# A change to a kernel

A Trainium2 kernel in Tile. Each change is traced through the code before it is run; then its result is given, and at the end why.

## The inputs

From the reference program:

~~~python
D_MODEL = 1024
BATCH = 1
SEQ = 1024
DEPTH = 1
CHUNK = 64
Q_BLOCK = 128
POOL_WINDOWS = (2, 4, 8, 16)
N_POOL_GROUPS = len(POOL_WINDOWS)
POOL_GROUP_DIM = D_MODEL // 8
POOL_DIM = N_POOL_GROUPS * POOL_GROUP_DIM
N_HEADS = 8
HEAD_DIM = D_MODEL // 16
V_HEAD_DIM = 2 * HEAD_DIM
QK_DIM = N_HEADS * 2 * HEAD_DIM
V_DIM = N_HEADS * V_HEAD_DIM
IN_DIM = POOL_DIM + 2 * QK_DIM + V_DIM
D_FF = 4 * D_MODEL
N_BRANCHES = 2
EPS = 1e-6
kernel_name = "hybrid_pool_diffattn_gated_encoder"
_drawn_inputs = setup_inputs
def setup_inputs(seed: int = 0) -> dict:
    key = jax.random.key(seed)
    ks = jax.random.split(key, 20)
    f32 = jnp.float32
    def nrm(k, shape, fan_in):
        return jax.random.normal(k, shape, f32) * (fan_in ** -0.5)
    def gain(k, shape):
        return 1.0 + 0.05 * jax.random.normal(k, shape, f32)
    return {
        "x": jax.random.normal(ks[0], (BATCH, SEQ, D_MODEL), f32),
        "g_mix": gain(ks[1], (DEPTH, D_MODEL)),
        "w_in": nrm(ks[2], (DEPTH, D_MODEL, IN_DIM), D_MODEL),
        "w_pool_grp": nrm(ks[3], (DEPTH, N_POOL_GROUPS, POOL_GROUP_DIM, POOL_GROUP_DIM), POOL_GROUP_DIM),
        "pool_scale": gain(ks[4], (DEPTH, POOL_DIM)),
        "g_q": gain(ks[5], (DEPTH, HEAD_DIM)),
        "g_k": gain(ks[6], (DEPTH, HEAD_DIM)),
        "lambda_qk": 0.1 * jax.random.normal(ks[7], (DEPTH, 4, HEAD_DIM), f32),
        "g_sub": gain(ks[8], (DEPTH, V_HEAD_DIM)),
        "w_branch_pool": nrm(ks[9], (DEPTH, POOL_DIM, D_MODEL), POOL_DIM),
        "w_branch_attn": nrm(ks[10], (DEPTH, V_DIM, D_MODEL), V_DIM),
        "w_gate": nrm(ks[11], (DEPTH, D_MODEL, N_BRANCHES * D_MODEL), D_MODEL),
        "b_gate": 0.01 * jax.random.normal(ks[12], (DEPTH, N_BRANCHES * D_MODEL), f32),
        "w_out": nrm(ks[13], (DEPTH, D_MODEL, D_MODEL), D_MODEL),
        "g_ffn": gain(ks[14], (DEPTH, D_MODEL)),
        "w_up": nrm(ks[15], (DEPTH, D_MODEL, D_FF), D_MODEL),
        "w_down": nrm(ks[16], (DEPTH, D_FF, D_MODEL), D_FF),
    }
def setup_inputs(seed=0):
    import zlib
    import numpy as np
    out = dict(_drawn_inputs(seed))
    spreads = {}
    factors = {'pool_scale': 2.671, 'g_q': 2.828, 'g_k': 2.782, 'g_sub': 2.739, 'b_gate': 8.0}
    for name, (base, spread) in spreads.items():
        noise = np.random.default_rng([zlib.crc32(name.encode()), seed]).standard_normal(out[name].shape)
        drawn = base * np.exp(spread * noise) if base else spread * noise
        out[name] = __import__('jax').numpy.asarray(drawn.astype(out[name].dtype))
    for name, factor in factors.items():
        out[name] = (out[name] * factor).astype(out[name].dtype)
    return out
~~~

## The kernel

This version passes the check below. Parts that the changes do not touch are left out, as marked.

~~~python
from contextlib import ExitStack, contextmanager, nullcontext
import concourse.bass as bass
import concourse.tile as tile
from concourse import mybir
from concourse.masks import make_identity
from concourse._compat import with_exitstack
F32 = mybir.dt.float32
F32R = mybir.dt.float32r
I32 = mybir.dt.int32
AF = mybir.ActivationFunctionType
ALU = mybir.AluOpType
AX = mybir.AxisListType
PSUM = bass.MemoryType.PSUM
DRAM = bass.MemoryType.DRAM
P = 128
S = 1024
D = 1024
NT = S // P
NK = D // P
# ... lines 20 to 23 left out
EPS = 1e-6
MASKED = 1.0e30
BIG = 3.0e38
LAMBDA_INIT = 0.2
N_U, N_W, N_RAW, N_V = 11, 8, 2, 6
N_FW, N_FR, N_FO = 4, 2, 2
N_Q, N_QN = 2, 3
N_Z, N_S, N_T, N_F = 2, 2, 2, 1
N_YU = 5
N_QKVW = 8 * H
NX = [-9, -9, -9, -9, 2, 2, 3, 3]
LX = [-2, -2, -2, -2, 0, 0, 1, 1]
FU = 170
N_W1, N_W2 = 9, 16
POOL_W = (3,)
# ... lines 39 to 51 stand in the diff
}
O_TAIL = "a0 70 n0 71 n1 72 n2 40 s0 n3 73 41 s1 42 t0 s2 43 t1 s3"
A_ROOM = {"1": 1, "2": 0, "6": 1, "5": 0, "3": 1, "7": 0, "4": 1}
N_OP, N_E1, N_E2, N_R1, N_R2 = 8, 11, 6, 4, 3
@with_exitstack
def encoder_kernel(
    ctx: ExitStack,
    tc: tile.TileContext,
    x: bass.AP,
    g_mix: bass.AP,
    w_in: bass.AP,
# ... lines 63 to 77 left out
):
    nc = tc.nc
    x, out = x[0], out[0]
    w_in, w_gate, w_out = w_in[0], w_gate[0], w_out[0]
# ... lines 82 to 84 left out
    dram = ctx.enter_context(tc.tile_pool(name="dram", bufs=1, space=DRAM))
    ops = ctx.enter_context(ExitStack())
    wpool = ops.enter_context(tc.tile_pool(name="wpool", bufs=1))
# ... lines 88 to 90 left out
    fwpool = mix.enter_context(tc.tile_pool(name="fwpool", bufs=N_FW))
# ... lines 92 to 94 left out
    fq = attn.enter_context(tc.tile_pool(name="fq", bufs=1))
    up = attn.enter_context(tc.tile_pool(name="up", bufs=N_U))
    ps_z = mix.enter_context(tc.tile_pool(name="ps_z", bufs=N_Z, space=PSUM))
    ps_f = mix.enter_context(tc.tile_pool(name="ps_f", bufs=N_F, space=PSUM))
    def pad(pool_, n):
        pool_.tile([P, n], F32, tag=f"pad{n}", name=f"pad{n}")
    pad(fq, 32)
    hcount = [0]
    def htile(shape, dt, name, th):
        if th == 0:
            hcount[0] += 1
        return (hp1 if th else hp0[(hcount[0] - 1) // 4 % 2]).tile(shape, dt, tag="H", name=name)
    def ut(shape, dt, name):
        return up.tile(shape, dt, tag="U", name=name)
    def raw(shape, name):
        return rpool.tile(shape, F32, tag="raw", name=name)
    def f(ap):
        return ap.bitcast(F32)
    def split(hi, lo, src, lo_eng=None):
        made = nc.scalar.copy(hi, src)
        (lo_eng or nc.vector).tensor_tensor(lo, src, f(hi), op=ALU.subtract)
        return made
    def mm3(ps, lhs_hi, lhs_lo, rhs_hi, rhs_lo, first, last, more=False):
        kw = {"skip_group_check": True} if more else {}
        nc.tensor.matmul(ps, lhs_hi, rhs_hi, start=first, stop=False, **kw)
        nc.tensor.matmul(ps, lhs_hi, rhs_lo, start=False, stop=False, **kw)
        return nc.tensor.matmul(ps, lhs_lo, rhs_hi, start=False, stop=last, **kw)
    wcount = [0]
    def wt(shape, name, dt=F32R):
        wcount[0] += 1
        if wcount[0] > N_QKVW and (wcount[0] - N_QKVW - 1) % (N_W + N_FW) >= N_W:
            return fw_tile(shape, name, dt)
        return w_tile(shape, name, (wcount[0] - 1 - (N_QKVW if wcount[0] > N_QKVW else 0)) % (N_W if wcount[0] <= N_QKVW else N_W + N_FW) // 4 % 2, dt)
    def w_tile(shape, name, i, dt=F32R):
        return wpool.tile(shape, dt, tag=f"W{int(i)}", name=name, bufs=N_W // 2)
    fwcount, fw_all = [0], [True]
    def fw_tile(shape, name, dt=F32R):
        n = fwcount[0]
        fwcount[0] += 1
        return fwpool.tile(shape, dt, tag="fT" if fw_all[0] and n // 2 % 2 else "fw", name=name, bufs=N_FW // 2)
    def fo_tile(name):
        return fp.tile([P, 528], F32, tag="fo", name=name, bufs=N_FO)
    def fr_tile(shape, name):
        return fp.tile(shape, F32, tag="fr", name=name, bufs=N_FR)
    def fu_tile(name):
        return fq.tile([P, S], F32, tag="fu", name=name)
    def load_cols(src, c0, name, nk=NK):
        rw = raw([P, nk, P], f"r{name}")
        nc.sync.dma_start(rw, src[0 : nk * P, c0 : c0 + P].rearrange("(kk p) c -> p kk c", p=P))
        ws = []
        for j in range(0, nk, 4):
            w = wt([P, 2, 4, P], f"w{name}_{j}")
            split(w[:, 0], w[:, 1], rw[:, j : j + 4, :], nc.gpsimd)
            ws.append(w)
        return ws
    def load_cols2(src, c0, name):
        rw = raw([P, 4, 2 * P], f"r{name}")
        nc.sync.dma_start(rw, src[0 : 4 * P, c0 : c0 + 2 * P].rearrange("(kk p) c -> p kk c", p=P))
        ws = []
        for j in range(2):
            w = wt([P, 2, 4, P], f"w{name}_{j}")
            split(w[:, 0], w[:, 1], rw[:, :, j * P : (j + 1) * P], nc.gpsimd)
            ws.append([w])
        return ws
    loads = {}
    def load_rows(src, r0, c0, name, tile_fn):
        rw = raw([P, 2, 512], f"r{name}")
        loads[name[:2]] = nc.sync.dma_start(rw, src[r0 : r0 + 2 * P, c0 : c0 + 512].rearrange("(kk p) c -> p kk c", p=P))
        ws = []
        for j in range(2):
            w = tile_fn([P, 2, 512], f"w{name}_{j}")
            split(w[:, 0], w[:, 1], rw[:, j, :], nc.gpsimd)
            ws.append(w)
        return ws
    def proj_T(ps, ws, rhs, th, nk=NK):
        for k in range(nk):
            w = ws[k // 4]
            r_hi, r_lo = rhs(k, th)
            mm3(ps, w[:, 0, k % 4, :], w[:, 1, k % 4, :], r_hi, r_lo, k == 0, k == nk - 1)
        return ps
    def load_split(src, r0, name, tile_fn, scale=None):
        rw = raw([P, S], f"r{name}") if scale is None else wt([P, S], f"r{name}", F32)
        nc.sync.dma_start(rw, src[r0 : r0 + P, :])
        if scale is not None:
            rbs, row = scale
            n = S // len(rbs)
            for i, rb in enumerate(rbs):
                js = slice(i * n, (i + 1) * n)
                nc.sync.dma_start(rb, row[js].partition_broadcast(P))
                nc.vector.scalar_tensor_tensor(rw[:, js], rw[:, js], gs, rb, op0=ALU.mult, op1=ALU.mult)
        ts = []
        for th in range(2):
            t = tile_fn([P, 2, 512], F32R, f"{name}_{th}", th)
            split(t[:, 0, :], t[:, 1, :], rw[:, th * 512 : (th + 1) * 512])
            ts.append(t)
        return ts
    def gate(gts, c):
        for gt, c0, c1 in gts:
            for th in range(c0 // 512, c1 // 512):
                nc.sync.dma_start(gt[:, th * 512 - c0 : th * 512 - c0 + 512], gd[c % NK][th if c < NK else 3 - th])
            nc.scalar.activation(gt, gt, AF.Sigmoid, bias=cols[:, c : c + 1], scale=1.0 if c < NK else -1.0)
    def whole(g):
        return [(g, 0, S)], [g[:, 0:512], g[:, 512:S]]
    def pair(t):
        return t[:, 0, :], t[:, 1, :]
    def branch_pool(d, ws, ps_fn):
        m = htile([P, S], F32, f"mp{d}", 1)
        for th in range(2):
            ps = proj_T(ps_fn(f"bp{d}_{th}"), ws, lambda k, th: pair(ypT[k][th]), th, nk=4)
            nc.scalar.copy(m[:, th * 512 : (th + 1) * 512], ps)
        mp.append(m)
# ... lines 206 to 218 left out
    g_cols = const.tile([P, NK], F32, name="g_cols")
    y_dram = dram.tile([D, S], F32, name="y_dram")
    r_dram = dram.tile([H, S], F32, name="r_dram")
    p_dram = dram.tile([POOLD, S], F32, name="p_dram")
    gd = [dram.tile([4, P, 512], F32, name=f"gd{c}") for c in range(NK)]
    gw_sum = {i: dram.tile([S // 2, D], F32, name=f"gw_sum{i}") for i in "1234"}
    h_dram = [[dram.tile([S // 2, 512], F32, name=f"h_dram{i}{j}") for j in range(2)] for i in range(2)]
    t2_dram = dram.tile([S // 2, 512], F32, name="t2_dram")
    yd = dram.tile([S, D], F32, name="yd")
    marks = {}
    def rsq(dst, ss, n, c):
        nc.vector.tensor_scalar(dst, ss, c, EPS, op0=ALU.mult, op1=ALU.add)
        marks["POOL"] = nc.gpsimd.tensor_tensor(dst, dst, mhalf[:, :n], op=ALU.pow).ins
    def norm_transpose(xt, gb, t, dst, hn, small, banks):
        th, c0 = t // 4, (t % 4) * P
# ... lines 234 to 237 left out
        for j in range(2):
            js = slice(j * 512, (j + 1) * 512)
            nc.vector.scalar_tensor_tensor(hn[:, js], xt[:, js], rs, gb[:, js], op0=ALU.mult, op1=ALU.mult)
            trp, trtag = banks[j % len(banks)]
            ps = trp.tile([P, 512], F32, tag=trtag, name=f"hps{t}_{j}")
            for i in range(4):
                k = 4 * j + i
                nc.tensor.transpose(ps[:, i * P : (i + 1) * P], hn[:, k * P : (k + 1) * P], identf)
            for i in range(2):
                kp = 2 * j + i
                src = ps[:, i * 256 : (i + 1) * 256].rearrange("p (a b) -> p a b", a=2)
                h_hi[t] = split(dst[kp, th, 0][:, :, c0 : c0 + P], dst[kp, th, 1][:, :, c0 : c0 + P], src)
    h_hi = {}
    def alloc_T(tile_fn, prefix, th):
        return {
            (kp, th, hl): tile_fn([P, 2, 512], F32R, f"{prefix}{kp}_{th}_{hl}", th)
# ... lines 254 to 270 stand in the diff
        pool, tag = (ps_f, "f") if nb[0] % 3 == 0 else (ps_z, "z")
        return pool.tile([P, 512], F32, tag=tag, name=name)
    def fill_bank(name):
        return ps_f.tile([P, 512], F32, tag="f", name=name)
    def fill_proj(ws, th, name, bank_fn=fill_bank):
        ps = bank_fn(name)
        for k in range(NK):
            w = ws[k // 4]
            mm3(
                ps, w[:, 0, k % 4, :], w[:, 1, k % 4, :],
# ... lines 281 to 293 stand in the diff
            nc.scalar.copy(u[:, th * 512 : (th + 1) * 512], ps)
            n0 = 16 * th
            src = u[:, 512 * th - n0 : 512 * (th + 1)]
            n = 512 + n0
            cur, sh = src, 1
            while sh < win:
                nxt = fo_tile(f"sum{g}_{th}_{sh}")
                nc.gpsimd.tensor_copy(nxt[:, 0:sh], cur[:, 0:sh])
                nc.vector.tensor_tensor(nxt[:, sh:n], cur[:, sh:n], cur[:, 0 : n - sh], op=ALU.add)
                cur = nxt
                sh *= 2
            e = 0
            if th == 0:
                e = win - 1
                nc.vector.tensor_tensor(cur[:, 0:e], cur[:, 0:e], inv[:, 0:e], op=ALU.mult)
                nc.vector.tensor_tensor(cur[:, 0:e], cur[:, 0:e], src[:, 0:e], op=ALU.subtract)
            e += n0
            nc.vector.scalar_tensor_tensor(
                cur[:, e:n], cur[:, e:n], 1.0 / win, src[:, e:n], op0=ALU.mult, op1=ALU.subtract
# ... lines 313 to 318 stand in the diff
            yp = fo_tile(f"yps{g}_{th}")
            nc.scalar.activation(yp[:, 0:512], ps, AF.Copy, scale=cols[:, 16 + g : 17 + g])
            nc.scalar.dma_start(p_dram[g * P : (g + 1) * P, th * 512 : (th + 1) * 512], yp[:, 0:512])
    def gate_sums(what):
        def wq(i, j):
            return w_gate[j * 512 : (j + 1) * 512, i * D : (i + 1) * D]
        n = int(what[1])
        if what[0] in "hi":
            kp, th = n // 2, n % 2
            dst = h_dram[kp // 2][th][kp % 2 * 256 : kp % 2 * 256 + 256, :].rearrange("(i p) c -> p i c", p=P)
            if what[0] == "i":
                with tc.issue_after(marks["POOL"]):
                    nc.gpsimd.dma_start(dst, f(hT[kp, th, 1]), accum_op=ALU.add)
# ... lines 332 to 373 stand in the diff
            "5": (gw_sum["1"], 0, c0), "6": (gw_sum["2"], 0, c0), "7": (gw_sum["3"], 0, c0),
# ... lines 375 to 430 stand in the diff
        ps_o = ph.enter_context(tc.tile_pool(name="ps_o", bufs=1, space=PSUM))
        ps_t = ph.enter_context(tc.tile_pool(name="ps_t", bufs=N_T, space=PSUM))
        def s1(shape, dt, name, tag, bufs=1):
            return sp.tile(shape, dt, tag=tag, name=name, bufs=bufs)
        xs = {}
        queued = {}
        in_turn = [True]
        @contextmanager
        def behind():
            with ExitStack() as stack:
                for ins in queued.values():
                    stack.enter_context(tc.issue_after(ins))
                yield
        def q(make, *args, **kw):
            if not in_turn[0]:
                return make(*args, **kw)
            with behind():
                done = make(*args, **kw)
            queued[done.ins.engine] = done.ins
            return done
        def utf(shape, name):
            return ut(shape, F32, name)
        def kv_tiles(h):
            K = [ut([P, 2, 512], F32R, f"K{h}_{i}") for i in range(2)]
            V = [ut([P, 4, 2, P], F32R, f"V{h}_{i}") for i in range(2)]
            KV[h] = (K, V)
        def load_x(t):
            xs[t] = htile([P, D], F32, f"x{t}", 1) if t < 2 else ut([P, D], F32, f"x{t}")
# ... lines 459 to 461 left out
        w_qkv = w_in[:, POOLD:].rearrange("(kk p) (s c) -> p kk s c", p=P, s=3)
        Wh = {}
        raws = {}
        def load_w(h, kp, raw_fn=raw):
            rw = raw_fn([P, 2, 384], f"rqkv{h}_{kp}")
            for i in range(2):
                q(
                    nc.sync.dma_start, rw[:, i, :].rearrange("p (s c) -> p s c", s=3),
                    w_qkv[:, 2 * kp + i, :, h * P : (h + 1) * P],
                )
            raws[h, kp] = rw
        def hn_tile(t):
            if t == 0:
                return htile([P, D], F32, "hn0", 1)
            return fu_tile(f"hn{t}") if FU >> t & 1 else ut([P, D], F32, f"hn{t}")
        def norm_x(t):
            if t % 4 == 0:
                hT.update(alloc_T(htile, "hT", t // 4))
            norm_transpose(xs.pop(t), gmb, t, hT, hn_tile(t), sp, [(ps_t, "tr"), (ps_s, "sc")])
        def split_w(h, kp, eng):
            rw = raws.pop((h, kp))
            for i in range(2):
                w = wt([P, 2, 384], f"wqkv{h}_{2 * kp + i}")
                split(w[:, 0, :], w[:, 1, :], rw[:, i, :], eng)
                Wh.setdefault(h, []).append(w)
        KV = {}
        hT = {}
# ... lines 489 to 496 left out
        def early(shape, name):
            return htile(shape, F32, name, 1)
        g_rows = early([NK, P], "g_rows")
# ... lines 500 to 513 left out
        hT.update(alloc_T(htile, "hT", 0))
        gmb = ut([P, D], F32, "gmb")
# ... lines 516 to 524 left out
        def scale(t):
            xt, hn, ss, s1_, rs = row[t]
            if t < 2:
                q(
                    dve.tensor_tensor_reduce, out=hn[:, 512:D], in0=xt[:, 512:D], in1=xt[:, 512:D],
                    scale=1.0, scalar=D * EPS, op0=ALU.mult, op1=ALU.add, accum_out=s1_,
# ... lines 531 to 533 left out
                q(dve.tensor_scalar, rs, s1_, ss, 1.0 / D, op0=ALU.add, op1=ALU.mult)
            else:
                q(dve.tensor_scalar, rs, ss, 1.0 / D, EPS, op0=ALU.mult, op1=ALU.add)
            if t == 0:
                q(dve.tensor_tensor, hn[:, 0:512], xt[:, 0:512], gmb[:, 0:512], op=ALU.mult)
            q(pol.tensor_tensor, rs, rs, mhalf[:, 0:1], op=ALU.pow)
        def scale_1():
            xt, hn, ss, s1_, rs = row[1]
            q(dve.tensor_scalar, rs, s1_, ss, 1.0 / D, op0=ALU.add, op1=ALU.mult)
            q(pol.tensor_tensor, rs, rs, mhalf[:, 0:1], op=ALU.pow)
        def turn(t, j):
            xt, hn, ss, s1_, rs = row[t]
            js = halves[j]
# ... lines 547 to 557 left out
        def split_h(t, kp, ps):
            src = ps[:, kp % 2 * 256 : (kp % 2 + 1) * 256].rearrange("p (a b) -> p a b", a=2)
            hi, lo = (hT[kp, 0, hl][:, :, t * P : (t + 1) * P] for hl in range(2))
            h_hi[t] = q(act.copy, hi, src)
            q(dve.tensor_tensor, lo, src, f(hi), op=ALU.subtract)
        def split_k(k, hi=True):
# ... lines 564 to 585 left out
        h0 = [turn(0, j) for j in range(2)]
# ... lines 587 to 599 left out
        h1 = [turn(1, 0)]
# ... lines 601 to 612 left out
        h2 = [turn(2, j) for j in range(2)]
# ... lines 614 to 618 left out
        rows = sp.tile([32, P], F32, name="rows")
# ... lines 620 to 641 left out
        def small_params():
            nc.vector.tensor_tensor(lp, lqk[:, 0:4:2, :], lqk[:, 1:4:2, :], op=ALU.mult)
            nc.vector.tensor_reduce(ls, lp, axis=AX.X, op=ALU.add)
            nc.scalar.activation(ls, ls, AF.Exp)
            nc.vector.scalar_tensor_tensor(
                nlam, ls[:, 1:2], -LAMBDA_INIT, ls[:, 0:1], op0=ALU.add, op1=ALU.subtract
# ... lines 648 to 650 left out
        nlam = sp.tile([P, 1], F32, name="nlam")
# ... lines 652 to 658 left out
        def head_start(h):
            kv_tiles(h)
            Zs[h] = sp.tile([P, 2, NT], F32, tag="Z", name=f"Z{h}", bufs=2)
# ... lines 662 to 665 left out
        def stage_qkv(h, t):
            th, c0 = t // 4, (t % 4) * P
            z = ps_z.tile([P, 512], F32, tag="z", name=f"z{h}_{t}")
            st[h, t] = {"z": z}
            for k in range(NK):
                l_hi = hT[k // 2, th, 0][:, k % 2, c0 : c0 + P]
                l_lo = hT[k // 2, th, 1][:, k % 2, c0 : c0 + P]
                w = Wh[h][k]
                mm3(z[:, 0:384], l_hi, l_lo, w[:, 0, :], w[:, 1, :], k == 0, k == NK - 1)
                yield
        def stage_prep(h, t):
# ... lines 677 to 680 left out
            nc.scalar.activation(
                sq[:, :, 0:HD], z[:, 0:256].rearrange("p (a b) -> p a b", a=4), AF.Square, scale=HD ** -0.5
            )
            nc.vector.tensor_reduce(ms, sq, axis=AX.X, op=ALU.add)
            marks["POOL"] = nc.gpsimd.tensor_tensor(ms, ms, mhalf[:, 0:4], op=ALU.pow).ins
            split(V[th][:, t % 4, 0, :], V[th][:, t % 4, 1, :], z[:, 256:384])
            qn = s1([P, 4, HD], F32, f"qn{h}_{t}", "qn", N_QN)
            nc.vector.tensor_tensor(
# ... lines 689 to 691 left out
                op=ALU.mult,
            )
            st[h, t] = {"qn": qn}
            yield
        def stage_qkT(h, t):
            th, c0 = t // 4, (t % 4) * P
            if t == 0:
                nc.gpsimd.tensor_scalar(gghs[h], gcol, -(2.0 ** (h + 1)), None, op0=ALU.mult)
# ... lines 700 to 710 left out
            c1 = c0 + 2 * P
            for m in range(2):
                own, other = halves[m], halves[1 - m]
                q, k = tr[own, 0 : 2 * P], tr[own, 2 * P : 4 * P]
                k_hi, q_hi = K[own, m, c0:c1], Q[own, m, 0, :]
                g = gghs[h][own]
                nc.scalar.activation(k_hi, k, AF.Copy, scale=g)
                nc.vector.scalar_tensor_tensor(K[other, m, c0:c1], k, g, f(k_hi), op0=ALU.mult, op1=ALU.subtract)
                nc.scalar.copy(q_hi, q)
                nc.vector.tensor_tensor(Q[other, m, 0, :], q, f(q_hi), op=ALU.subtract)
                nc.vector.tensor_tensor(Q[own, m, 1, :], q, f(q_hi), op=ALU.subtract)
                nc.scalar.copy(Q[other, m, 1, :], q)
            for j in range(2):
                st[h, t + j]["Q"] = Q[:, :, :, j * P : (j + 1) * P]
            yield
        def stage_scores(h, t):
            K, Q = KV[h][0], st[h, t]["Q"]
            n = (t + 1) * P
            if t < 4:
                sb = ut([P, 2, 512], F32, f"s{h}_{t}")
                s = [sb[:, 0, :], sb[:, 1, :]]
            else:
                s = [ut([P, S], F32, f"s{h}_{t}_{i}") for i in range(2)]
            nm = sp.tile([P, 2, 2], F32, tag="nm", name=f"nm{h}_{t}", bufs=3)
            Z = Zs[h]
            o0 = S - P - P * t
            for i in range(2):
                last = None
                for c in range(0, n, 512):
# ... lines 740 to 742 left out
                    dst = sc[:, 0:w]
                    if w == P:
                        rhs = rhs.unsqueeze(1).broadcast_to([P, 2, P])
                        dst = sc[:, 0 : 2 * P].rearrange("p (a b) -> p a b", a=2)
                    nc.tensor.matmul(dst, Q[:, i, 0, :], rhs, start=True, stop=False)
                    nc.tensor.matmul(dst, Q[:, i, 1, :], rhs, start=False, stop=True)
                    acc = nm[:, i, c // 512 : c // 512 + 1]
                    nc.vector.tensor_tensor_reduce(
                        out=s[i][:, c : c + w], in0=sc[:, 0:w], in1=dist[:, o0 + c : o0 + c + w],
                        scale=2.0 ** -(h + 1), scalar=BIG if last is None else last,
                        op0=ALU.add, op1=ALU.min, accum_out=acc,
                    )
# ... lines 755 to 768 stand in the diff
            if (h, t) == (H - 1, NT - 1):
                nc.vector.tensor_scalar(zero, Z[:, 1, t : t + 1], 0.0, None, op0=ALU.mult)
            st[h, t]["a"] = s[0]
            yield
        def new_AT(h, p):
            views, groups = {}, []
            for j in range(0, 2 * p + 2, 4):
                if 2 * p + 2 - j >= 4:
                    hi = ut([P, 4, 256], F32R, f"AT{h}_{p}_{j}h")
                    lo = ut([P, 4, 256], F32R, f"AT{h}_{p}_{j}l")
                else:
                    b = ut([P, 2, 2, 256], F32R, f"AT{h}_{p}_{j}")
                    hi, lo = b[:, 0], b[:, 1]
                groups.append((hi, lo))
                for i in range(min(4, 2 * p + 2 - j)):
                    views[j + i] = (hi[:, i, :], lo[:, i, :])
            for v in views[2 * p + 1]:
                nc.gpsimd.memset(f(v[:, 0:P]), 0.0)
            ATs[h, p] = (views, groups)
        def stage_aT(h, t):
# ... lines 789 to 791 left out
            groups = ATs[h, p][1]
            a = st[h, t]["a"]
            for j in range((t + 4) // 4):
# ... lines 795 to 801 left out
                hi, lo = groups[j]
                split(hi[:, 0:nb, qc : qc + P], lo[:, 0:nb, qc : qc + P], src)
                if j == (t + 4) // 4 - 1:
                    del st[h, t]
                yield
        def stage_pv(h, p):
            V, views = KV[h][1], ATs.pop((h, p))[0]
            po = ps_o.tile([P, 512], F32, tag="o", name=f"po{h}_{p}")
            nkt = 2 * p + 2
            for kt in range(nkt):
                v = V[kt // 4]
                mm3(
# ... lines 814 to 816 left out
                if kt % 2 and kt < nkt - 1:
                    yield
# ... lines 819 to 821 left out
            nc.scalar.copy(oS, po[:, 0:256])
# ... lines 823 to 826 left out
            split(oqs[:, 0, :], oqs[:, 1, :], oq)
            st[h, p, "o"] = (po, oq, oqs)
            yield
        def stage_ssq(h, p):
            po, oq, oqs = st.pop((h, p, "o"))
            nc.tensor.matmul(po[:, 256:512], ones, oqs[:, 0, :], start=True, stop=False)
            nc.tensor.matmul(po[:, 256:512], ones, oqs[:, 1, :], start=False, stop=True)
            for i in range(2):
                nc.vector.tensor_tensor_reduce(
                    out=oq[:, i * P : (i + 1) * P], in0=po[:, 256 + i * P : 256 + (i + 1) * P], in1=identf,
                    scale=1.0, scalar=0.0, op0=ALU.mult, op1=ALU.add,
                    accum_out=SS[h][:, 2 * p + i : 2 * p + i + 1],
                )
            yield
        def stage_norm(h):
# ... lines 842 to 844 left out
            nc.vector.tensor_tensor(r, SS[h], rz, op=ALU.mult)
            nc.vector.tensor_tensor(r, r, rz, op=ALU.mult)
            nc.vector.tensor_scalar(r, r, 1.0 / P, EPS, op0=ALU.mult, op1=ALU.add)
            nc.gpsimd.tensor_tensor(r, r, mhalf, op=ALU.pow)
            nc.gpsimd.tensor_tensor(r, r, rz, op=ALU.mult)
            tr = ps_t.tile([P, 512], F32, tag="tr", name=f"trr{h}")
            nc.tensor.transpose(tr[0:NT, 0:P], r, identf)
            rT = sp.tile([NT, P], F32, tag="rT", name=f"rT{h}")
            nc.scalar.copy(rT, tr[0:NT, 0:P])
            nc.scalar.dma_start(r_dram[h].rearrange("(t q) -> t q", q=P), rT)
            yield
# ... lines 856 to 859 left out
        def stage(w, g):
            h, t = divmod(g, NT)
            if w == "A":
                if t == 0:
                    head_start(h)
                yield from stage_qkv(h, t)
            elif w == "B":
                yield from stage_prep(h, t)
            elif w == "C" and t % 2:
                yield from stage_qkT(h, t - 1)
            elif w == "D":
                yield from stage_scores(h, t)
            elif w == "E":
                yield from stage_aT(h, t)
            elif w == "F" and t % 2:
                yield from stage_pv(h, t // 2)
            elif w == "H" and t % 2:
                yield from stage_ssq(h, t // 2)
            elif w == "R" and t == NT - 1:
                yield from stage_norm(h)
            elif w == "W" and t == 0 and h:
# ... lines 881 to 886 stand in the diff
                if LX[t] == g:
                    load_x(t)
            for t in range(1, NT):
                if NX[t] == g:
                    with tc.issue_after(h_hi[t - 2].ins) if t < 6 else nullcontext():
                        norm_x(t)
            if g == G_DIST:
                with behind():
                    distances()
            if g == G_COLS:
# ... lines 897 to 902 stand in the diff
                    i = g - tok[1]
                    gens[tok] = stage(tok[0], i) if 0 <= i < N else iter(())
                next(gens[tok], None)
            for gen in gens.values():
                for _ in gen:
                    pass
            while made < F_UNITS and made < (g - F_FROM) * F_PACE:
                made += next(units)
# ... lines 911 to 916 stand in the diff
        eng.tensor_tensor(out_, a, b, op=ALU.subtract)
    dve, pool = nc.vector, nc.gpsimd
    vpool = attn.enter_context(tc.tile_pool(name="vpool", bufs=N_V))
    pb = mix.enter_context(tc.tile_pool(name="pb", bufs=5, space=PSUM))
    nbank = [0]
    def vt(shape, dt, name):
        return vpool.tile(shape, dt, tag="V", name=name)
    def bank(name):
        nbank[0] += 1
        i = nbank[0] % 8
        if 1 <= i <= 3:
            return (ps_f if i == 3 else ps_z).tile([P, 512], F32, tag="f" if i == 3 else "z", name=name)
        return pb.tile([P, 512], F32, tag="b", name=name)
    def ypt_tile(shape, dt, name, th):
        return htile(shape, dt, name, 0)
    def yt_tile(d):
        fn = ut if d < N_YU else vt
        return lambda shape, dt, name, th: fn(shape, dt, name)
    def tmp(name):
        nbank[1] += 1
        return fr_tile([P, 512], name) if nbank[1] % 4 in (1, 2) else fo_tile(name)[:, 0:512]
    nbank.append(0)
# ... lines 939 to 941 left out
    w_sum = [dram.tile([S // 2, D], F32, name=f"w_sum{i}") for i in range(2)]
    def w_out_sums(d):
        b1, b2 = (vt([P, D], F32, f"wos{d}_{i}") for i in range(2))
        for i, b in enumerate((b1, b2)):
            nc.sync.dma_start(b, w_out[(d + 4 * i) * P : (d + 4 * i + 1) * P, :])
        (b11, b12), (b21, b22) = ((b[:, 0:512], b[:, 512:D]) for b in (b1, b2))
# ... lines 948 to 951 left out
        for i, b in enumerate((b1, b2)):
            nc.sync.dma_start(w_sum[i][d * P : (d + 1) * P, :], b)
    for d in range(NK):
        if d % 2 == 0 and d + 2 < NK:
            ws_bp[d + 2] = load_cols2(w_branch_pool, (d + 2) * P, f"bp{d + 2}")
        elif d > NK - 4:
# ... lines 958 to 962 left out
        if d % 4 < 2:
            rb = [fu_tile(f"rb{d}") if d % 2 else ut([P, S], F32, f"rb{d}")]
        else:
            rb = [tmp(f"rb{d}_{i}") for i in range(2)]
        yT.append(load_split(y_dram, d * P, f"yT{d}", yt_tile(d), (rb, r_dram[d])))
    def half(d, th):
        return mp[d][:, th * 512 : (th + 1) * 512]
    def a_set(j, d):
        t = hp0[A_ROOM[j]].tile([P, 2, 512], F32R, tag="H", name=f"A{j}_{d}")
        a_sets.setdefault(j, []).append(t)
        split(t[:, 0, :], t[:, 1, :], half(*A_RAW[j](d)))
    a_sets = {}
    for d in range(NK):
        if d + 2 < NK:
            ws_ba[d + 2] = load_cols(w_branch_attn, (d + 2) * P, f"ba{d + 2}")
        ws = ws_ba.pop(d)
        gp = [tmp(f"gp{d}_{th}") for th in range(2)]
        gate([(gp[0], 0, 512), (gp[1], 512, S)], d)
        for th in range(2):
            nc.vector.tensor_tensor(half(d, th), half(d, th), gp[th], op=ALU.mult)
        ga = fu_tile(f"ga{d}") if d % 2 else ut([P, S], F32, f"ga{d}")
        gate(whole(ga)[0], NK + d)
        for th in range(2):
            hs = slice(th * 512, (th + 1) * 512)
            ps = proj_T(bank(f"ba{d}_{th}"), ws, lambda k, th: pair(yT[k][th]), th)
            mg = tmp(f"mg{d}_{th}")
            nc.vector.tensor_tensor(mg, ps, ga[:, hs], op=ALU.mult)
            add(pool, half(d, th), mg, half(d, th))
            if th == 0:
                a_set("1" if d < 4 else "2", d % 4)
        if d >= 4:
            e = d - 4
            add(dve, half(e, 1), half(e, 1), half(d, 1))
# ... lines 996 to 998 left out
    def pool_of(stack, name, bufs, space=None, side=None):
        kw = {} if space is None else {"space": space}
        return stack.enter_context(
            tc.tile_pool(name=name, bufs=bufs, reuse_waits="tile", side=side, **kw)
# ... lines 1003 to 1007 left out
    pr1 = pool_of(hs, "pr1", N_R1, side="right")
    pr2 = [pool_of(hs, "pr20", 1, side="right")]
    nt = pool_of(norms, "nt", 1, side="right")
    py = [pool_of(norms, f"py{i}", 1, side="right") for i in range(4)]
    Bq = {
        q: tuple(nb_pool.tile([P, 4, 512], F32R, tag="h", name=f"B{q}{i}") for i in "hl")
# ... lines 1014 to 1022 left out
    def w_set(j):
        src, d0, dh = W_SRC[j]
        room = fw_tile if j in "67" else lambda shape, name: w_tile(shape, name, j not in "23")
        ws = []
# ... lines 1027 to 1029 left out
    def o_product(ps, j, t, ws):
        c0 = t * P
# ... lines 1032 to 1041 left out
    def b_split(q, c0, src, eng):
        hi, lo = Bq[q]
# ... lines 1044 to 1048 left out
        nc.scalar.activation(sq, src, AF.Square, accum_out=squares[t][:, j : j + 1])
    def norm_scale(t, src):
# ... lines 1051 to 1055 left out
        for j in range(2):
            js = slice(j * 512, (j + 1) * 512)
# ... lines 1058 to 1063 left out
        ps = [bank_fn(j, f"hb{t}_{j}") for j in range(2)]
# ... lines 1065 to 1094 left out
    ws = {j: w_set(j) for j in "12"}
# ... lines 1096 to 1105 left out
        ps = pb.tile([P, 512], F32, tag="b", name=f"oY{t}")
# ... lines 1107 to 1138 left out
    for step in O_TAIL.split():
# ... lines 1140 to 1167 left out
    by = pool_of(mlp_ps, "by", 1, PSUM)
    bm = pool_of(mlp_ps, "bm", 1, PSUM)
    bx = pool_of(mlp_ps, "bx", 1, PSUM)
    def ev(name, shape=(P, 512)):
        return e1.tile(list(shape), F32, tag="ev", name=name)
# ... lines 1173 to 1175 left out
    def second_half(t, after=None):
        c0 = (t - 4) * P
# ... lines 1178 to 1182 left out
        cs = slice(c0, c0 + P)
# ... lines 1184 to 1187 left out
    def combine(q):
        for t in range(4, NT):
            c0 = (t - 4) * P
# ... lines 1191 to 1202 left out
    NP = w_up.shape[1] // 256
# ... lines 1204 to 1207 left out
    SIDES = {
# ... lines 1209 to 1213 left out
    def u_product(ps, j, a):
        hi, lo = Bq[SIDES[j][1]]
# ... lines 1216 to 1227 left out
    def up_pair(p):
        cols_p = w_up[:, p * 2 * P : (p + 1) * 2 * P].rearrange("(kk p) (i c) -> i p kk c", p=P, i=2)
        def load(i, pool_):
            r = pool_.tile([P, NK, P], F32, tag="rw", name=f"wu{p}_{i}")
# ... lines 1232 to 1236 left out
        A = load(0, pr1)
# ... lines 1238 to 1249 left out
        def store(name, src, queue=nc.sync):
# ... lines 1251 to 1268 left out
        Z = zp.tile([P, 512], F32, tag=zt, name=f"Z{p}", bufs=zb)
# ... lines 1270 to 1297 left out
    pairs = [up_pair(p) for p in range(NP)]
# ... lines 1299 to 1303 left out
        for _ in range(2 - p):
# ... lines 1305 to 1325 left out
    for _ in pairs[0]:
# ... lines 1327 to 1335 left out
        for _ in pairs[p]:
# ... lines 1337 to 1352 left out
    def kept(tag, q):
# ... lines 1354 to 1356 left out
    def quarter(j, q, ab, dh):
        nraw[1] += j not in "1t"
        first = q % 4 < 2 if j == "1" else j != "t" and nraw[1] % 3 == 0
        r = prws[0 if first else 1].tile([P, 2, 512], F32, tag="rw", name=f"wd{j}_{q}_{ab}{dh}")
# ... lines 1361 to 1389 left out
    def operands(j, q):
# ... lines 1391 to 1394 left out
        for n, src, pool_ in (("u", ur, puo), ("w", second(j, q), pwo)):
            hi, lo = (pool_.tile([P, 2, 512], F32R, tag="op", name=f"{n}{j}_{q}{x}") for x in "hl")
# ... lines 1397 to 1466 left out
def kernel(**inputs):
# ... lines 1468 to 1474 left out
    for name in _INS:
        a = _np.ascontiguousarray(inputs[name])
        arrays[f"in_{name}_dram"] = a
        args.append(nc.dram_tensor(f"in_{name}_dram", a.shape, _mybir.dt.from_np(a.dtype), kind="ExternalInput").ap())
    for i, (shape, dtype) in enumerate(_OUTS):
        dt = _mybir.dt.from_np(_np.dtype(dtype))
        args.append(nc.dram_tensor(f"out_{i}_dram", shape, dt, kind="ExternalOutput").ap())
# ... lines 1482 to 1486 left out
~~~

## The check

Each version is built for the chip and then run in the instruction-level simulator with its race detector on. The run must end, and the outputs must be finite and agree with the reference within bounds. A version can fail by a data race, a semaphore race, a deadlock, NaN or inf, wrong values, a read of memory that it has not written, or a refusal by the build. The simulator fills memory that was never written with NaN and refuses most reads of bytes that still belong to an earlier tile. Tile gives a tile its slot at its first write; tiles of one tag take their slots in the order in which the code first writes them, while other ready work may be reordered; a deadlock over slots is found when the kernel is built.

## Change 1, to the kernel above

~~~diff
--- before.py
+++ after.py
@@ -39,13 +39,15 @@
 G_DIST, G_COLS = 3, 2
 O = "B1 C2 H7 D4 R8 E5 F6 W-2 A0"
 ORDER = [(w[0], int(w[1:])) for w in O.split()]
-F_FROM, F_PACE, F_UNITS = 4, 1.03, 62
-G_PLAN = "A A A U A U A U A U A A . tB B B B B B B B B . t6 6 6 6 6 6 6 6 6 . t4 4 4 4 4 4 4 4 4 . t7 7 7 7 7 7 7 7 7"
+F_FROM, F_PACE, F_UNITS = 4, 0.72, 42
+G_PLAN = "A U A U A U A U A A A A B B B B B B B B"
 G_SUMS = {
-    9: "h0", 10: "i0 c1", 11: "h1", 12: "i1 a10", 13: "a11", 14: "h2", 15: "i2 c2", 16: "h3", 17: "i3 c3", 18: "a20",
-    19: "a21", 20: "h4", 21: "i4 a30", 22: "a31", 23: "h5", 24: "i5 c4", 25: "h6", 26: "i6 a40", 27: "a41", 28: "h7", 29: "i7",
+    9: "h0 h1", 10: "i0 c10", 11: "i1 c11", 12: "h2 a10", 13: "i2 a11",
+    17: "h3 c20 c30", 18: "i3 c21 c31", 19: "h4 a20", 20: "i4 a21", 21: "h5 a30",
+    25: "i5 a31 c40", 26: "h6 c41", 27: "i6 a40", 28: "h7 a41", 29: "i7",
 }
-G_TO = {"1": (1, 4), "2": (0, 1), "6": (1, 4), "7": (2, 4), "5": (2, 3), "3": (1, 2), "4": (3, 4)}
+G_TO = {"1": (1, 4), "2": (0, 1), "5": (2, 3), "3": (1, 2)}
+T1_FROM, T_FROM = 41, 61
 A_RAW = {
     "1": lambda d: (d, 0), "2": lambda d: (d + 4, 0), "6": lambda d: (d, 0), "5": lambda d: (d, 1),
     "3": lambda d: (d + 4, 0), "7": lambda d: (d, 1), "4": lambda d: (d + 4, 1),
@@ -254,17 +256,6 @@
             for kp in range(NK // 2)
             for hl in range(2)
         }
-    def fill_w(src, c0, name):
-        ws = []
-        for j in range(2):
-            rw = fr_tile([P, 4, P], f"fr{name}_{j}")
-            nc.sync.dma_start(
-                rw, src[j * 512 : (j + 1) * 512, c0 : c0 + P].rearrange("(kk p) c -> p kk c", p=P)
-            )
-            w = fw_tile([P, 2, 4, P], f"fw{name}_{j}")
-            split(w[:, 0], w[:, 1], rw, nc.gpsimd)
-            ws.append(w)
-        return ws
     nb = [0]
     def spare_bank(name):
         nb[0] += 1
@@ -281,13 +272,10 @@
                 hT[k // 2, th, 0][:, k % 2, :], hT[k // 2, th, 1][:, k % 2, :], k == 0, k == NK - 1,
             )
         return ps
-    def pool_group(g):
+    def pool_group(g, ws):
         win = WINDOWS[g]
-        ws = fill_w(w_in, g * P, f"pool{g}")
         rg = fr_tile([P, P], f"rgrp{g}")
         nc.sync.dma_start(rg, w_pool_grp[g])
-        wg = fq.tile([P, 2, P], F32R, tag="wg", name=f"wgrp{g}")
-        split(wg[:, 0, :], wg[:, 1, :], rg, nc.gpsimd)
         u = fu_tile(f"u{g}")
         for th in range(2):
             ps = fill_proj(ws, th, f"u{g}_{th}")
@@ -313,6 +301,10 @@
             )
             m = fq.tile([P, 2, 512], F32R, tag="mx", name=f"mix{g}_{th}")
             split(m[:, 0, :], m[:, 1, :], cur[:, n0:n])
+            if th == 0:
+                wg = fq.tile([P, 2, P], F32R, tag="wg", name=f"wgrp{g}")
+                with held("ACT"):
+                    split(wg[:, 0, :], wg[:, 1, :], rg, nc.gpsimd)
             yield
             ps = ps_f.tile([P, 512], F32, tag="f", name=f"yp{g}_{th}")
             mm3(ps, wg[:, 0, :], wg[:, 1, :], m[:, 0, :], m[:, 1, :], True, True)
@@ -332,42 +324,74 @@
             else:
                 with tc.issue_after(marks["SP"]):
                     nc.sync.dma_start(dst, f(hT[kp, th, 0]))
-        elif what[0] == "c":
-            src = (None, wq(1, 0), gw_sum["1"], wq(1, 0), gw_sum["2"])[n]
-            with tc.issue_after(marks["SP"]):
-                nc.sync.dma_start(gw_sum[what[1]], src)
         else:
-            src = (None, wq(1, 1), wq(0, 0), wq(0, 0), wq(0, 1))[n]
+            pairs = {"c": (wq(1, 0), gw_sum["1"], wq(1, 0), gw_sum["2"]), "a": (wq(1, 1), wq(0, 0), wq(0, 0), wq(0, 1))}
             r = slice(int(what[2]) * 256, int(what[2]) * 256 + 256)
-            with tc.issue_after(marks["POOL"]):
-                nc.gpsimd.dma_start(gw_sum[what[1]][r, :], src[r, :], accum_op=ALU.add, max_dma_last_dim=1024)
+            dst, src = gw_sum[what[1]][r, :], pairs[what[0]][n - 1][r, :]
+            with tc.issue_after(marks["SP" if what[0] == "c" else "POOL"]):
+                if what[0] == "c":
+                    nc.sync.dma_start(dst, src)
+                else:
+                    nc.gpsimd.dma_start(dst, src, accum_op=ALU.add, max_dma_last_dim=1024)
     T = {}
-    def t_set(j):
+    def held(mark):
+        return tc.issue_after(marks[mark])
+    def t1_set():
+        rws = {}
+        for step in range(6):
+            k = step - 1
+            if 0 <= k < 4:
+                if k < 2:
+                    t = fq.tile([P, 2, 512], F32R, tag=("fu", "mx")[k], name=f"T5_{k}")
+                else:
+                    t = fwpool.tile([P, 2, 512], F32R, tag="fT", name=f"T5_{k}", bufs=N_FW // 2)
+                T["5", k] = t
+                rw = rws.pop(k)
+                a, b = rw[:, 0:512], rw[:, 512:S]
+                with held("DVE"):
+                    nc.vector.tensor_tensor(a, a, b, op=ALU.subtract)
+                nc.sync.dma_start(t2_dram[k * P : (k + 1) * P, :], a)
+                split(t[:, 0, :], t[:, 1, :], a)
+            if step < 4:
+                rw = rws[step] = raw([P, S], f"rT5_{step}")
+                for i in range(2):
+                    nc.sync.dma_start(rw[:, i * 512 : (i + 1) * 512], h_dram[0][i][step * P : (step + 1) * P, :])
+            if step == 5:
+                with held("POOL"):
+                    nc.gpsimd.dma_start(t2_dram, h_dram[1][1], accum_op=ALU.add, max_dma_last_dim=1024)
+            yield
+    def t_sets():
+        rws = []
         for k in range(4):
-            if k < 2:
-                t = fq.tile([P, 2, 512], F32R, tag=("fu", "mx")[k], name=f"T{j}_{k}")
-            else:
-                t = fwpool.tile([P, 2, 512], F32R, tag="fT", name=f"T{j}_{k}", bufs=N_FW // 2)
-            T[j, k] = t
             rows = slice(k * P, (k + 1) * P)
-            rw = raw([P, S], f"rT{j}_{k}")
-            a, b = rw[:, 0:512], rw[:, 512:S]
-            if j == "6":
-                nc.sync.dma_start(a, t2_dram[rows, :])
-            else:
-                sa, sb = {
-                    "5": (h_dram[0][0], h_dram[0][1]), "7": (h_dram[1][1], h_dram[0][1]), "4": (t2_dram, h_dram[1][0]),
-                }[j]
-                nc.sync.dma_start(a, sa[rows, :])
-                nc.sync.dma_start(b, sb[rows, :])
-                nc.vector.tensor_tensor(a, a, b, op=ALU.subtract)
-            if j == "5":
-                nc.sync.dma_start(t2_dram[rows, :], a)
-            split(t[:, 0, :], t[:, 1, :], a)
-        if j == "5":
-            nc.gpsimd.dma_start(t2_dram, h_dram[1][1], accum_op=ALU.add, max_dma_last_dim=1024)
+            for srcs in ((t2_dram, h_dram[1][0]), (h_dram[1][1], h_dram[0][1])):
+                rw = htile([P, S], F32, f"rT{k}", 0)
+                for i in range(2):
+                    nc.sync.dma_start(rw[:, i * 512 : (i + 1) * 512], srcs[i][rows, :])
+                rws.append(rw)
+        for _ in range(3):
+            yield
+        for j in "674":
+            for k in range(4):
+                if j == "7":
+                    t = w_tile([P, 2, 512], f"T{j}_{k}", 1)
+                else:
+                    t = htile([P, 2, 512], F32R, f"T{j}_{k}", 1)
+                T[j, k] = t
+                hi, lo = t[:, 0, :], t[:, 1, :]
+                rw = rws[2 * k + (j == "7")]
+                a, b = rw[:, 0:512], rw[:, 512:S]
+                with held("DVE"):
+                    if j == "6":
+                        with held("ACT"):
+                            nc.scalar.activation(hi, a, AF.Copy, scale=-1.0)
+                        nc.vector.scalar_tensor_tensor(lo, a, -1.0, f(hi), op0=ALU.mult, op1=ALU.subtract)
+                    else:
+                        nc.vector.tensor_tensor(b, a, b, op=ALU.subtract)
+                        split(hi, lo, b)
+            yield
     g_unit, in_tail = [0], [False]
-    def gate_weights(j, c):
+    def gate_raw(j, c, make):
         c0 = c * P
         src, r0, c0 = {
             "1": (w_gate, 0, c0), "2": (w_gate, 512, c0), "4": (w_gate, 512, D + c0), "3": (gw_sum["4"], 0, c0),
@@ -375,56 +399,103 @@
         }[j]
         n = g_unit[0]
         g_unit[0] += 1
-        rw = fr_tile([P, 4, P], f"frg{j}_{c}")
+        rw = make([P, 4, P], f"frg{j}_{c}")
         with ExitStack() as later:
-            if n < 6:
+            if n < 4:
                 later.enter_context(tc.issue_after(h_hi[n // 2 + 2].ins))
                 later.enter_context(tc.issue_after(loads["x3"].ins))
             marks["SP"] = nc.sync.dma_start(rw, src[r0 : r0 + 512, c0 : c0 + P].rearrange("(kk p) c -> p kk c", p=P)).ins
-            w = fw_tile([P, 2, 4, P], f"fwg{j}_{c}")
-            split(w[:, 0], w[:, 1], rw, nc.gpsimd)
-        return w
-    def gate_unit(js, c):
-        ws = [gate_weights(j, c) for j in js]
-        ps = (spare_bank if in_tail[0] else fill_bank)(f"g{js}_{c}")
-        for n, (j, w) in enumerate(zip(js, ws)):
-            for k in range(4):
-                if j in "123":
-                    b = [hT[k // 2 + 2 * (j != "1"), int(j == "3"), hl][:, k % 2, :] for hl in range(2)]
-                else:
-                    b = pair(T[j, k])
-                mm3(ps, w[:, 0, k, :], w[:, 1, k, :], *b, k == 0 and n == 0, k == 3, n > 0)
+        return rw
+    def gate_matmuls(ps, j, w, first):
+        for k in range(4):
+            if j in "123":
+                b = [hT[k // 2 + 2 * (j != "1"), int(j == "3"), hl][:, k % 2, :] for hl in range(2)]
+            else:
+                b = pair(T[j, k])
+            mm3(ps, w[:, 0, k, :], w[:, 1, k, :], *b, k == 0 and first, k == 3, not first)
+    def load_unit(w, c):
+        if w == "U":
+            rws = []
+            for j in range(2):
+                rw = fr_tile([P, 4, P], f"frpool{c}_{j}")
+                marks["SP"] = nc.sync.dma_start(
+                    rw, w_in[j * 512 : (j + 1) * 512, c * P : (c + 1) * P].rearrange("(kk p) c -> p kk c", p=P)
+                ).ins
+                rws.append(rw)
+            return rws
+        return [gate_raw(j, c, fr_tile) for j in {"A": "12", "B": "53"}[w]]
+    def split_unit(w, c, rws):
+        ws = []
+        for i, rw in enumerate(rws):
+            wt_ = fw_tile([P, 2, 4, P], f"fw{w}{c}_{i}")
+            with held("ACT") if "ACT" in marks else nullcontext():
+                split(wt_[:, 0], wt_[:, 1], rw, nc.gpsimd)
+            ws.append(wt_)
+        return ws
+    def gate_unit(w, c, ws):
+        ps = (spare_bank if in_tail[0] else fill_bank)(f"g{w}_{c}")
+        for n, (j, wj) in enumerate(zip({"A": "12", "B": "53"}[w], ws)):
+            gate_matmuls(ps, j, wj, n == 0)
             fo = fo_tile(f"go{j}_{c}")
-            if j == "6":
-                nc.scalar.activation(fo[:, 0:512], ps, AF.Copy, scale=-1.0)
-            else:
-                nc.scalar.copy(fo[:, 0:512], ps)
+            nc.scalar.copy(fo[:, 0:512], ps)
             q0, q1 = G_TO[j]
             dst = gd[c][q0:q1].rearrange("q p t -> p q t")
             from_ = fo[:, 0:512].unsqueeze(1).broadcast_to([P, q1 - q0, 512])
-            if j in "12":
+            if w == "A":
                 nc.scalar.dma_start(dst, from_)
             else:
                 nc.gpsimd.dma_start(dst, from_, accum_op=ALU.add)
     def fillers():
-        turn, groups = {}, 0
+        units, turn = [], {}
         for w in G_PLAN.split():
-            if w[0] == "t":
-                fw_all[0] = False
-                t_set(w[1].replace("B", "5"))
-            elif w == ".":
-                yield 1
-            elif w == "U":
-                for _ in pool_group(groups):
+            units.append((w, turn.setdefault(w, 0)))
+            turn[w] += 1
+        nxt = load_unit(*units[0])
+        for i, (w, c) in enumerate(units):
+            fw_all[0] = i < units.index(("B", 0)) - 2
+            ws = split_unit(w, c, nxt)
+            def ahead():
+                return load_unit(*units[i + 1]) if i + 1 < len(units) else None
+            if w == "U":
+                gen = pool_group(c, ws)
+                next(gen)
+                yield 2
+                nxt = ahead()
+                for _ in gen:
                     yield 2
-                groups += 1
             else:
-                js = {"A": "12", "B": "53"}.get(w, w)
-                gate_unit(js, turn.setdefault(w, 0))
-                turn[w] += 1
-                yield len(js)
-        fw_all[0] = True
-        fwcount[0] = 0
+                nxt = ahead()
+                gate_unit(w, c, ws)
+                yield 2
+    def last_gates():
+        nw = [0]
+        def raw_tile(shape, name):
+            if nw[0] % 4 < 2:
+                return fr_tile(shape, name)
+            return fo_tile(name)[:, 0:512].rearrange("p (a b) -> p a b", a=4)
+        def weights(j, c):
+            rw = gate_raw(j, c, raw_tile)
+            nw[0] += 1
+            w = (w_tile if nw[0] % 6 < 4 else lambda s, n, i: fwpool.tile(s, F32R, tag="fw", name=n, bufs=N_FW // 2))(
+                [P, 2, 4, P], f"w{j}_{c}", 0
+            )
+            split(w[:, 0], w[:, 1], rw, nc.gpsimd)
+            return w
+        for c0 in range(0, NK, 2):
+            cs = (c0, c0 + 1)
+            ps = {c: spare_bank(f"gX_{c}") for c in cs}
+            kept = {}
+            for c in cs:
+                b2, b1 = ut([P, 2, 512], F32, f"gk{c}"), ut([P, 512], F32, f"gl{c}")
+                nc.sync.dma_start(b2, gd[c][1:3].rearrange("q p t -> p q t"))
+                nc.sync.dma_start(b1, gd[c][3])
+                kept[c] = {"6": b2[:, 0, :], "7": b2[:, 1, :], "4": b1}
+            for j in "674":
+                for c in cs:
+                    gate_matmuls(ps[c], j, weights(j, c), j == "6")
+                    k = kept[c][j]
+                    nc.vector.tensor_tensor(k, ps[c], k, op=ALU.add)
+                    nc.scalar.dma_start(gd[c]["674".index(j) + 1], k)
     with ExitStack() as ph:
         sp = ph.enter_context(tc.tile_pool(name="sp", bufs=1))
         ps_s = ph.enter_context(tc.tile_pool(name="ps_s", bufs=N_S, space=PSUM))
@@ -755,14 +826,16 @@
                     last = acc
                     if c + 512 < n:
                         yield
-                nc.scalar.activation(
+                marks["ACT"] = nc.scalar.activation(
                     s[i][:, 0:n], s[i][:, 0:n], AF.Exp, bias=last, scale=-1.0, accum_out=Z[:, i, t : t + 1]
-                )
+                ).ins
                 if i == 0:
                     yield
             cf = sp.tile([P, 1], F32, tag="cf", name=f"cf{h}_{t}", bufs=3)
             nc.vector.reciprocal(cf, Z[:, 1, t : t + 1])
-            nc.vector.scalar_tensor_tensor(cf, cf, Z[:, 0, t : t + 1], nlam, op0=ALU.mult, op1=ALU.mult)
+            marks["DVE"] = nc.vector.scalar_tensor_tensor(
+                cf, cf, Z[:, 0, t : t + 1], nlam, op0=ALU.mult, op1=ALU.mult
+            ).ins
             nc.vector.scalar_tensor_tensor(
                 s[0][:, 0:n], s[1][:, 0:n], cf, s[0][:, 0:n], op0=ALU.mult, op1=ALU.add
             )
@@ -881,6 +954,7 @@
                 for kp in range(NK // 2):
                     load_w(h, kp)
                     split_w(h, kp, nc.gpsimd)
+        t1_prep, t_prep = t1_set(), t_sets()
         units, made = fillers(), 0
         for g in range(-2, N + 10):
             for t in range(4, NT):
@@ -897,6 +971,10 @@
                 columns()
             for what in G_SUMS.get(g, "").split():
                 gate_sums(what)
+            if g >= T1_FROM:
+                next(t1_prep, None)
+            if T_FROM <= g < T_FROM + 5:
+                next(t_prep, None)
             gens = {}
             for tok in ORDER:
                 if tok not in gens:
@@ -911,6 +989,9 @@
         in_tail[0] = True
         for _ in units:
             pass
+        for _ in t_prep:
+            pass
+        last_gates()
     def add(eng, out_, a, b):
         eng.tensor_tensor(out_, a, b, op=ALU.add)
     def sub(eng, out_, a, b):
~~~

### Trace

1. Hunks in order.
- Constants: filler plan cut to 20 units (8 A, 4 U, 8 B), new pace, new `G_SUMS`, `T1_FROM, T_FROM = 41, 61`.
- `fill_w` is deleted; `pool_group` takes `ws`, and its `wg` split moves after `mix` (tags fr, wg).
- `gate_sums`: "c" copies become half copies into `gw_sum`.
- `t_set` becomes `t1_set` (T5: tags fu, mx, fT, raw) and `t_sets` (rT in hp0, T6/T4 in hp1, T7 in W1).
- `gate_weights`/`gate_unit` are split into `gate_raw`, `load_unit`, `split_unit` and `gate_matmuls`; `fillers` looks one unit ahead and no longer restores `fw_all` and `fwcount`; `last_gates` is new (fr, fo, W0, fw, U, z, f).
- `stage_scores` records `marks["ACT"]` and `marks["DVE"]`; the main loop and tail call the generators.

2. Is each `gw_sum` half ready when read? c10 at g=10, a10 at 12, c20 at 17, a20 at 19, c40 at 25, a40 at 27. The 1-halves run 11, 13, 18, 20, 26, 28. c30/c31 (17, 18) precede a30/a31 (21, 25). Sources by `n - 1` match the old tables. All are DRAM tiles with tracked accesses. Closed.

3. Filler timing. The condition is `made < (g - F_FROM) * F_PACE`. Unit 0 runs at g=5, unit 1 (first U) at g=7. Each A or B yields 2, each U 4, total 48; 42 are made in the loop, so three B units fall in the tail. Is `marks["ACT"]` set before the unguarded `held("ACT")` in `pool_group`? D4 runs scores from g=4, before g=7. `marks["SP"]` is set at g=5, before "h0" at g=9. Closed.

4. T5 slots. The fourth U ends at g=38 (made=24). T5_0 takes fu at g=42, T5_1 takes mx at g=43. Unit 9, the last under `i < 10`, splits into fT at g=41 and its matmuls follow in the same trip; T5_2 and T5_3 take fT at g=44 and 45. The first B runs at g=49. Its early load at g=46 reads `gw_sum["1"]` and `["4"]`, finished at g=28. Closed.

5. Look-ahead and fr. Code order per unit is: split the two raws, then (U) load and split `rg`, then load the next two raws. Two slots suffice because every fr tile is read before the pair after it is written. Closed by `nxt = ahead()` following `next(gen)`.

6. rT tiles. `htile(..., 0)` takes hp0 at g=61. The last `hT[.,0,.]` reads are stage_qkv at g=59 (t=3) and A unit 11 at g=46. T6 at g=64 takes four hp1 places; kp 0 and 1 of th=1 are last read at g=63. B's "3" reads kp 2 and 3 until the tail; T4 is made after `for _ in units`. T7 takes W1 at g=65, after head 7's projections at g=63. Sizes are all 4 KiB. Closed.

7. Values. T6 = -t2, T7 = h11 - h01, T4 = t2 - h10; `b` receives the difference, so `a` survives for "6". `last_gates` accumulates 6, then 7, then 4 into one bank and adds each prefix to quarters 1, 2, 3. The old `G_TO` ranges (1,4) negated, (2,4) and (3,4) give the same sums. The VectorE add has one PSUM input, as the Trainium skill's PSUM page requires. gd reloads follow the accumulating DMAs through tracked DRAM tiles. Closed.

8. The removed reset. Old `fillers` ended with `fw_all[0] = True` and `fwcount[0] = 0`. The new one sets `fw_all[0] = i < units.index(("B", 0)) - 2` each trip; at i=19 that is 19 < 10, False, and no printed line sets it back. `fw_tile` then computes `"fT" if fw_all[0] and n // 2 % 2 else "fw"`, so every later call gives "fw" with `bufs=N_FW // 2`, which is 2. Before, four consecutive calls covered two fw and two fT slots. Does any later user need four?

9. First user: `wt` sends 4 of every 12 tiles to `fw_tile`, which is two consecutive `load_cols` results. `ws_ba[d + 2]` is loaded before `ws_ba.pop(d)`, so two such loads can overlap. With two slots the second load's split waits until the first load's projections end. Those projections need only their own tiles, yT and banks, so they can go ahead. That costs time but closes no cycle.

10. Second user: `room = fw_tile if j in "67"` in `w_set`. The other sets go to `w_tile` with `bufs=N_W // 2`, 4 slots. Each A set holds four tiles (`d % 4`, d 0 to 3 for "1"), a contraction of 512 rows, and `load_rows` makes one [P, 2, 512] tile per 128 rows. A matching weight set is therefore four tiles. The load lines 1027 to 1029 are left out, but the shapes require this count.

11. Run set "6" or "7" by hand. Tiles 0 and 1 take both fw slots. Tile 2's first write needs a release, which needs every reader of tile 0, including the product of the last t. The product for t=0 cannot finish without tiles 2 and 3. fT's two slots stay idle since nothing requests that tag any more.

12. Can reordering rescue it? Only if the first two k-steps of all four t run before any product ends, each in its own bank. For "7", `O_TAIL` reads "70 n0 71 n1 72": the norm of t=0 sits between products and uses banks of its own through `bank_fn`. If those share a tag with the product's bank, 71's bank must be first written after n0's, and n0 appears to await 70. Then 71 cannot read tile 0, tile 0 is not released, and tile 2 waits for ever. `o_product` and bank tags at 1032 to 1094 are left out, so the exact cycle is not fully printed, but four live weights over two slots is.

13. `last_gates` by comparison: each weight is read at once, W0 has 4 slots and fw 2, U needs four of 11, and the `spare_bank` pairs fit two z and one f. It closes.

14. Weighing: order, values and early slots hold. The lasting fault is the dropped restoration of `fw_all`, which halves the room for weight sets "6" and "7" below what one product reads. The forecast is a slot deadlock found at build; the doubt is the left-out product order.

Verdict before the run: it deadlocks (chance of passing: 16 in 100).

### Result

The version deadlocked.

~~~text
DeadlockException: Deadlock detected!
Tile wu3_1_10822 (needed by I-10823, InstDMACopy from kernel.py::1316) is waiting for a slot of tag 'rw' of pool 'pr20' (bufs=1); all of that tag's slots are held by wu0_1_10360.
Tile wo7_2_0_9795 (needed by I-9796, InstTensorCopy from kernel.py::116) is waiting for a slot of tag 'fw' of pool 'fwpool' (bufs=2); all of that tag's slots are held by wo7_0_0_9787, wo7_0_1_9790.
Tile AS2_0_10596 (needed by I-10597, InstTensorCopy from kernel.py::116) is waiting for a slot of tag 'W1' of pool 'wpool' (bufs=4); all of that tag's slots are held by wo4_0_0_9815, wo4_0_1_9818, wo4_2_0_9823, wo4_2_1_9826.
Tile A11_2_10476 (needed by I-10477, InstTensorCopy from kernel.py::116) is waiting for a slot of tag 'W0' of pool 'wpool' (bufs=4); all of that tag's slots are held by A11_0_10324, A11_1_10391, A12_0_10341, A12_1_10408.
Tile hb2_0_10021 (needed by I-10023, InstMatmult from kernel.py::1149) is waiting for a slot of tag 'z' of pool 'ps_z' (bufs=2); all of that tag's slots are held by hb0_0_9947, hb0_1_9948.
Tile hb3_0_10062 (needed by I-10064, InstMatmult from kernel.py::1149) is waiting for a slot of tag 'f' of pool 'ps_f' (bufs=1); all of that tag's slots are held by hb1_0_9984.
Tile oZ3_10081 (needed by I-10082, InstMatmult from kernel.py::121) is waiting for a slot of tag 'b' of pool 'pb' (bufs=5); all of that tag's slots are held by hb1_1_9985, hb3_1_10063, oZ0_9929, oZ1_9966, oZ2_10003.
Tile wu5_0_11094 (needed by I-11095, InstDMACopy from kernel.py::1316) is waiting for a slot of tag 'rw' of pool 'pr1' (bufs=4); all of that tag's slots are held by wu1_0_10387, wu2_0_10472, wu3_0_10520, wu4_0_10938.
If the tiles on a line above must be live at the same time, raise bufs= for their tag or give some of them another tag.
  line 1563, in kernel: with _tile.TileContext(nc, schedule_with_timeline_sim=True) as tc:
~~~

## Trying a fix

Steps 8, 10 and 11 found it. The message puts `wo7_2_0_9795` at tag `fw` of `fwpool` (bufs=2), held by `wo7_0_0_9787` and `wo7_0_1_9790`. The repair must restore alternation with `fT` once `fillers` ends, returning four slots to set "7".

~~~diff
--- before.py
+++ after.py
@@ -468,4 +468,6 @@
                 gate_unit(w, c, ws)
                 yield 2
+        fw_all[0] = True
+        fwcount[0] = 0
     def last_gates():
         nw = [0]
~~~

After the last B unit the tail exhausts `units`, so the two assignments run before any later `fw_tile` call. Four consecutive weights then take two `fw` and two `fT` slots, as before the change. `last_gates` names its tag directly and is unaffected; `fT` is free once T5's readers finish. The build stopped before simulation, so a race or a wrong value in the new gate sums could still show, though the traced sums and the eight added `hp0` tiles keep their rotation. Chance of passing: 87 in 100.

The patched version passed the check.

The passing run confirms that restoring `fw_all` clears the deadlock and that no second fault stood behind it in the check; the patched version was not run on a chip. The patch cures the fault for the check and gives up no part of the change. `fwcount[0] = 0` is not proven by itself: the counter is already 40, which leaves `n // 2 % 2` in the same phase. Placing the lines after `last_gates()` would also serve.

## Why change 1 failed

A tag's slots must cover the tiles that a consumer needs live together, unless the consumer can release some before it needs the rest. Tile gives a slot at the first write and refuses a cycle of such waits at build. The rule comes from the code and the build's message. In the passing kernel, the closing `fw_all[0] = True` in `fillers` gave every later `fw_tile` caller both tags again.

On a chip. The build stops while the instructions are being ordered, so no program exists and nothing reaches a chip.

The trace in hindsight. The forecast was right. Step 8 decided it, and steps 10 and 11 gave the four tiles over two slots; the message confirms the shortage for set "7". Set "6" is not among the waiting tiles.

Step 12 is not borne out in "71 cannot read tile 0": `oZ1` already holds a `b` bank, and `hb0_0` and `hb0_1` hold `z`, while `oZ0` still holds its own bank. The product that lacks a bank is `oZ3`. By its name and number it is `73` of `O_TAIL`; its first matmul is still waiting, so it has not read the first two weights and both stay held. It waits for a `b` slot, and `oZ0`, `oZ1` and `oZ2`, which hold three of the five, need the third weight to finish. The body of `o_product` is left out, so this reading of the cycle rests on the names in the message. The step rested on left-out lines and a guess.

Step 9 is too narrow in "two consecutive `load_cols` results": `wt` also serves `load_cols2` and scaled `load_split`.

Step 10's count was inferred past left-out lines; the names `wo4_0_0`, `wo4_0_1`, `wo4_2_0` and `wo4_2_1` support it. The patched version passed, so steps 7 and 13 hold as far as the check reaches.

To carry over. When a rewritten generator drops closing assignments to shared allocator state such as `fw_all`, evaluate the last value it leaves. Then compare each later caller's simultaneously live tiles with the slots that value selects.
